# A change to a kernel

A Trainium2 kernel in Tile for eight cores. Each change is traced through the code before it is run; then its result is given, and at the end why.

## The inputs

From the reference program:

~~~python
D_MODEL = 1024
BATCH = 1
SEQ = 512
DEPTH = 2
N_HEADS_A = 8
D_COMP_A = 32
D_V_A = 2 * D_COMP_A
WIDTH_A = N_HEADS_A * D_V_A
ROPE_DIMS = D_COMP_A // 4
ROPE_THETA = 500000.0
Q_BLOCK = 128
WIDTH_B = 512
CONV_WIDTH = 31
N_GROUPS_C = 4
GROUP_C = 128
WIDTH_C = N_GROUPS_C * GROUP_C
N_BRANCH = 3
IN_WIDTH = 3 * WIDTH_A + 2 * WIDTH_B + WIDTH_C
D_FF = -(-8 * D_MODEL // (3 * 256)) * 256
EPS = 1e-6
kernel_name = 'hybrid_diffattn_conformer_fnet_gated'
_drawn_inputs = setup_float32
def setup_float32(seed: int = 0) -> dict:
    key = jax.random.key(0)
    ks = jax.random.split(key, 24)
    f32 = jnp.float32
    L, D = DEPTH, D_MODEL
    def nrm(k, shape, scale):
        return jax.random.normal(k, shape, f32) * scale
    return {
        'x': nrm(ks[0], (BATCH, SEQ, D), 1.0),
        'norm1_g': 1.0 + nrm(ks[1], (L, D), 0.02),
        'w_in': nrm(ks[2], (L, D, IN_WIDTH), D ** -0.5),
        'qnorm_g': 1.0 + nrm(ks[3], (L, D_COMP_A), 0.02),
        'knorm_g': 1.0 + nrm(ks[4], (L, D_COMP_A), 0.02),
        'lambda_q1': nrm(ks[5], (L, D_COMP_A), 0.1),
        'lambda_k1': nrm(ks[6], (L, D_COMP_A), 0.1),
        'lambda_q2': nrm(ks[7], (L, D_COMP_A), 0.1),
        'lambda_k2': nrm(ks[8], (L, D_COMP_A), 0.1),
        'subln_g': 1.0 + nrm(ks[9], (L, D_V_A), 0.02),
        'w_proj_a': nrm(ks[10], (L, WIDTH_A, D), WIDTH_A ** -0.5),
        'conv_w': nrm(ks[11], (L, CONV_WIDTH, WIDTH_B), CONV_WIDTH ** -0.5),
        'conv_b': nrm(ks[12], (L, WIDTH_B), 0.02),
        'conv_ln_g': 1.0 + nrm(ks[13], (L, WIDTH_B), 0.02),
        'conv_ln_b': nrm(ks[14], (L, WIDTH_B), 0.02),
        'w_proj_b': nrm(ks[15], (L, WIDTH_B, D), WIDTH_B ** -0.5),
        'w_proj_c': nrm(ks[16], (L, WIDTH_C, D), WIDTH_C ** -0.5),
        'w_gate': nrm(ks[17], (L, D, N_BRANCH * D), D ** -0.5),
        'b_gate': nrm(ks[18], (L, N_BRANCH * D), 0.02),
        'w_out': nrm(ks[19], (L, D, D), D ** -0.5),
        'norm2_g': 1.0 + nrm(ks[20], (L, D), 0.02),
        'w_ffn_in': nrm(ks[21], (L, D, 2 * D_FF), D ** -0.5),
        'w_ffn_out': nrm(ks[22], (L, D_FF, D), D_FF ** -0.5),
    }
def setup_float32(seed=0):
    import zlib
    import numpy as np
    out = dict(_drawn_inputs(seed))
    spreads = {}
    factors = {'qnorm_g': 4.694,
     'knorm_g': 6.361,
     'lambda_k2': 3.086,
     'subln_g': 4.676,
     'conv_b': 3.154,
     'conv_ln_g': 5.307,
     'conv_ln_b': 5.81,
     'b_gate': 8.0,
     'norm2_g': 3.223}
    for name, (base, spread) in spreads.items():
        noise = np.random.default_rng([zlib.crc32(name.encode()), seed]).standard_normal(out[name].shape)
        drawn = base * np.exp(spread * noise) if base else spread * noise
        out[name] = __import__('jax').numpy.asarray(drawn.astype(out[name].dtype))
    for name, factor in factors.items():
        out[name] = (out[name] * factor).astype(out[name].dtype)
    return out
def setup_inputs():
    return {k: jnp.asarray(v).astype(jnp.bfloat16) for k, v in setup_float32(0).items()}
~~~

## The kernel

This version passes the check below. Parts that the changes do not touch are left out, as marked.

~~~python
import math
import numpy as np
import ml_dtypes
import concourse.bass as bass
from concourse import mybir
AF = mybir.ActivationFunctionType
ALU = mybir.AluOpType
AX = mybir.AxisListType
BF = mybir.dt.bfloat16
F32 = mybir.dt.float32
I32 = mybir.dt.int32
EPS = 1e-6
E = mybir.EngineType
S = 512
NC_ = 2
T = S // NC_
NB = T // 128
# ... lines 18 to 22 left out
def _consts():
    b16 = ml_dtypes.bfloat16
    ident = np.eye(128)
# ... lines 26 to 29 left out
    cb = np.concatenate([ident, ones, eye2, np.cos(ang), -np.sin(ang), np.repeat(np.eye(2), 64, axis=0)], axis=1).astype(b16)
# ... lines 31 to 43 left out
def kernel(tc, ins, outs):
# ... lines 45 to 52 left out
    V, A, PE, GP = nc.vector, nc.scalar, nc.tensor, nc.gpsimd
    with tc.sbuf_pool(name="w", bufs=1) as wp, tc.sbuf_pool(name="wk", bufs=2) as wk, tc.sbuf_pool(name="w1", bufs=1) as w1, \
            tc.psum_pool(name="mm", bufs=3) as pmm, \
            tc.psum_pool(name="at", bufs=3) as pat, tc.psum_pool(name="po", bufs=1) as ppo, tc.psum_pool(name="sm", bufs=1) as psm_, \
            tc.manual_schedule(engines={E.PE, E.Pool, E.DVE, E.Activation}):
        def mm_t(shape, dt=F32):
            return pmm.tile(shape, dt, name="mm", tag="mm")
        def at_t(shape, dt=F32):
            return pat.tile(shape, dt, name="at", tag="at")
        def sm_t(shape, dt=F32):
            return psm_.tile(shape, dt, name="sm", tag="sm")
        rb = {}
        for l in range(2):
            for c in range(NC_):
# ... lines 67 to 71 left out
        for c in range(NC_):
            rb["x3", c] = wp.tile([128, 8, T], BF, name=f"r_x3{c}")
            rb["s3", c] = wp.tile([128, 8, NB], F32, name=f"r_s3{c}")
        NSEM = 2 * (5 * NC_ + 2 + NC_) + 3 * NC_ + 8
        with tc.collective(replica_groups=G8, shared_outs=[t[:] for t in {id(t): t for t in rb.values()}.values()], sems=NSEM) as cc:
            sem_it = iter(cc.sems)
            def xchg(dst, src, **kw):
                sm = next(sem_it)
                inc = cc.remote_dma_broadcast_einops(dst, src, remote_sem=sm, **kw)
                cc.wait_inc(sm, inc, acquire=[dst])
            x = ins["x"]
            xts = [wk.tile([128, NB, 1024], BF, name=f"xt{i}", tag="ao") for i in range(2)]
            xv = x[0].rearrange("(b p) f -> p b f", p=128)
            own = bass.ds(pid * 128, 128)
            own64 = bass.ds(pid * 64, 64)
            def ld(**kw):
                hold(nc.sync.dma_start(**kw))
            gd = GP.dma_start
            W = [{}, {}]
            held = []
            def hold(dma):
                for after in held:
                    tc.add_manual_dep(dma.ins, after.ins.name, mybir.DependencyInfo(mybir.DependencyClass.Sync, mybir.DependencyReason.DATA), reason="load order")
            def load_win(l):
                w = W[l]["win"] = wp.tile([128, 8, 448], BF, name=f"win{l}", tag="win")
                wv = ins["w_in"][l].rearrange("(k p) f -> p k f", p=128)
                for i in range(5):
# ... lines 99 to 104 stand in the diff
            def load_wg(l):
                w = W[l]["wg"] = wp.tile([128, 8, 384], BF, name=f"wg{l}", tag="wg")
                wv = ins["w_gate"][l].rearrange("(k p) f -> p k f", p=128)
                for b in range(3):
                    ld(out=w[:, :, 128 * b:128 * b + 128], in_=wv[:, :, bass.ds(pid * 128 + 1024 * b, 128)])
            def load_proj(l):
                w = W[l]
                w["wab"] = wp.tile([128, 8, 128], BF, name=f"wab{l}", tag="wab")
                w["wc"] = wp.tile([128, 4, 128], BF, name=f"wc{l}", tag="wc")
                ld(out=w["wab"][0:64], in_=ins["w_proj_a"][l].rearrange("(k p) f -> p k f", p=64)[:, :, own])
                ld(out=w["wab"][64:128], in_=ins["w_proj_b"][l].rearrange("(k p) f -> p k f", p=64)[:, :, own])
                ld(out=w["wc"][:], in_=ins["w_proj_c"][l].rearrange("(k p) f -> p k f", p=128)[:, :, own])
            def load_wo(l):
                w = W[l]["wo"] = wp.tile([128, 8, 128], BF, name=f"wo{l}", tag="wo")
                ld(out=w[:], in_=ins["w_out"][l].rearrange("(k p) f -> p k f", p=128)[:, :, own])
            def load_wfi(l):
                w = W[l]["wfi"] = wp.tile([128, 8, 704], BF, name=f"wfi{l}", tag="wfi")
                wv = ins["w_ffn_in"][l].rearrange("(k p) f -> p k f", p=128)
                ld(out=w[:, :, 0:FC], in_=wv[:, :, bass.ds(pid * FC, FC)])
                ld(out=w[:, :, FC:2 * FC], in_=wv[:, :, bass.ds(pid * FC + DFF, FC)])
            def load_wfo(l):
                w = W[l]["wfo"] = wp.tile([128, 3, 1024], BF, name=f"wfo{l}", tag="wfo")
                wv = ins["w_ffn_out"][l]
                ld(out=w[:, 0:2, :], in_=wv[bass.ds(pid * FC, 256), :].rearrange("(i p) f -> p i f", p=128))
# ... lines 129 to 134 stand in the diff
            cbt = wp.tile([128, 578], BF, name="cbt")
            ld(out=xts[0][:], in_=xv[:, 0:NB, :])
            ld(out=cbt[:], in_=cbd[:, :])
            ld(out=smg[:], in_=ins["norm1_g"][0].rearrange("(k p) -> k p", p=128))
            ident, ones = cbt[:, 0:128], cbt[:, 128:256]
            eye2 = cbt[:, 256:320]
            CcT, nScT = cbt[:, 320:448], cbt[:, 448:576]
            hsel = cbt[:, 576:578]
            load_win(0)
            cosd_t = wp.tile([128, 64], F32, name="cosd_t")
            ld(out=cosd_t[:], in_=cfd[:, :])
            cosd = cosd_t[:].rearrange("p (b t e) -> p b t e", b=4, t=2)
            kT = wp.tile([128, 2, 512], BF, name="kT")
            qT = wp.tile([128, 2, 512], BF, name="qT")
            GP.memset(kT[96:97, :, :], 1.0)
            vt = wp.tile([128, 4, 72], BF, name="vt")
            GP.memset(vt[:, :, 64:65], 1.0)
            gpad = wp.tile([128, 544], BF, name="gpad")
            GP.memset(gpad[:], 0.0)
# ... lines 154 to 173 stand in the diff
            load_wo(0)
            def run(g, n=10 ** 6):
                for _ in range(n):
                    if next(g, None) is None:
                        break
            def later(n, g):
                for _ in range(n):
                    yield 1
                yield from g
            def steps(g, n):
                for _ in range(n):
                    if next(g, None) is None:
                        return
                    yield 1
# ... lines 188 to 190 left out
            def par(*gens):
                gens = list(gens)
                while gens:
                    gens = [g for g in gens if next(g, None) is not None]
# ... lines 195 to 205 left out
            def hilo(h, cols, n, scale):
                V.tensor_scalar(h[:, 0, :], cols, scale, None, op0=ALU.mult)
                yield 1
                V.scalar_tensor_tensor(h[:, 1, :], cols, scale, h[:, 0, :], op0=ALU.mult, op1=ALU.subtract)
# ... lines 210 to 212 left out
            def spread(ps, h, b, P):
                for i in range(2):
                    PE.matmul(ps, h[:, i, b:b + 1].to_broadcast([128, P]), ident, start=(i == 0), stop=(i == 1))
            def bcast(h, n, dst):
                ps = sm_t([128, n * 128])
                for b in range(n):
                    spread(ps[:, b * 128:(b + 1) * 128], h, b, 128)
                A.activation(dst, ps[:], AF.Copy)
# ... lines 221 to 225 left out
            def busy(ps, n):
                N = ps.shape[-1]
                for _ in range(n):
                    PE.matmul(ps, wz[:, 0:128], wz[:, 0:N], start=True, stop=True)
            psd = mm_t([128, 512])
            busy(psd[:], 8)
            psg = sm_t([128, 8], BF)
            PE.transpose(psg[:], smg[:], ident[0:8, 0:8])
            g1 = wp.tile([128, 8], F32, name="g1")
            V.tensor_copy(g1[:], psg[:])
# ... lines 236 to 238 left out
            rbc0 = wp.tile([128, 512], F32, name="rbc0")
            wq_hi = w1.tile([128, 8, 128], BF, name="wq_hi")
            wq_lo = w1.tile([128, 8, 128], BF, name="wq_lo")
            w0 = W[0]["win"]
            def x_in(c):
                for h in range(2):
                    ps = at_t([128, 4, T], BF)
                    for k in range(4):
                        for b in range(NB):
                            PE.transpose(ps[:, k, b * 128:(b + 1) * 128], xts[c][:, b, (4 * h + k) * 128:(4 * h + k + 1) * 128], ident)
# ... lines 249 to 267 stand in the diff
                PE.matmul(prow[:], ones[0:1, :], rowq[:], start=True, stop=True)
                for l in range(2):
                    V.tensor_copy(gqk[:, l].rearrange("p (a b) e -> p a b e", a=2),
                                  prow[:].rearrange("p (a l e) -> p l a e", a=2, l=2)[:, l].unsqueeze(2).to_broadcast([128, 2, 2, 32]))
            smT = wp.tile([128, 32], F32, name="smT")
            smh = wp.tile([128, 32], F32, name="smh")
            nlam = wp.tile([128, 2], F32, name="nlam")
            sgt = wp.tile([128, 2, 64], F32, name="sgt")
            dgw = []
            def small_params():
                psm = sm_t([128, 32], BF)
                PE.transpose(psm[:], sm[:], ident[0:32, 0:32])
# ... lines 280 to 284 left out
            GP.memset(taps[64:128, :, 15:16], 0.0)
            def tap_params():
                pt = sm_t([128, 2, 31])
                for h in range(2):
                    PE.matmul(pt[64 * h:64 * h + 64].rearrange("p l t -> p (l t)"), cwt[:], ident[0:62, 0:62], start=True, stop=True)
                V.tensor_scalar(taps[0:64], pt[0:64, :, 0:31:2], 0.5, None, op0=ALU.mult)
                V.tensor_scalar(taps[64:128, :, 0:15], pt[64:128, :, 1:31:2], 0.5, None, op0=ALU.mult)
            def tap_diag(l):
                d = wp.tile([128, 16, 64], BF, name=f"dgw{l}")
                GP.tensor_tensor(d[:], eye2.unsqueeze(1).to_broadcast([128, 16, 64]),
                                 taps[:, l, :].unsqueeze(2).to_broadcast([128, 16, 64]), op=ALU.mult)
                dgw.append(d)
            def lam_params():
                prow = mm_t([128, 384])
                PE.matmul(prow[:], ones[0:1, :], row[:], start=True, stop=True)
# ... lines 300 to 310 left out
                V.tensor_tensor(nlam[:], lame[:, 2:4], lame[:, 0:2], op=ALU.subtract)
# ... lines 312 to 315 left out
            xo = [wk.tile([128, T], F32, name=f"xo0_{c}", tag=f"xr{c}") for c in range(NC_)]
            def x_own():
                ps = sm_t([128, 512], BF)
                for b in range(4):
                    PE.transpose(ps[:, b * 128:(b + 1) * 128], xo_tok[:, b, :], ident)
                for c in range(NC_):
                    A.activation(xo[c][:], ps[:, c * T:(c + 1) * T], AF.Copy)
            xq = [rb["x3", c][:] for c in range(NC_)]
            xin = [rb["x2", 0, c][:] for c in range(NC_)]
            vxc = [vx[:, c * NB:(c + 1) * NB] for c in range(NC_)]
            rsc = [rs0[:, c * NB:(c + 1) * NB] for c in range(NC_)]
            rbc = [rbc0[:, c * T:(c + 1) * T] for c in range(NC_)]
            xown = [xo[c][:] for c in range(NC_)]
            def qk_in(l, c):
                w, X = W[l], xq[c]
                P1 = mm_t([128, NB, 128])
                for b in range(NB):
                    for k in range(8):
                        lt = X[:, k, b * 128:(b + 1) * 128]
                        if l == 0:
                            PE.matmul(P1[:, b, :], lt, wq_hi[:, k, :], start=(k == 0), stop=False)
                            PE.matmul(P1[:, b, :], lt, wq_lo[:, k, :], start=False, stop=(k == 7))
                        else:
                            PE.matmul(P1[:, b, :], lt, w["win"][:, k, 0:128], start=(k == 0), stop=(k == 7))
                return P1
            def qk_sq(P1):
                sq = wk.tile([128, NB, 128], F32, name="qk_sq")
                A.activation(sq[:], P1[:], AF.Square)
                return sq
            def qk_chain(l, c, P1, sq, qk3):
                b0 = c * NB
                t1 = wk.tile([128, NB, 4, 32], F32, name="qk_t1")
                ra = wk.tile([128, NB, 4, 8], F32, name="ra")
                rb_ = wk.tile([128, NB, 4, 8], F32, name="rbb")
                cw = cosd[:, b0:b0 + NB]
                def rope():
                    V.tensor_tensor(ra[:], t1[:, :, :, 0:8], cw[:, :, 0].unsqueeze(2).to_broadcast([128, NB, 4, 8]), op=ALU.mult)
                    yield 1
                    V.tensor_tensor(rb_[:], t1[:, :, :, 0:8], cw[:, :, 1].unsqueeze(2).to_broadcast([128, NB, 4, 8]), op=ALU.mult)
                    yield 1
                    V.tensor_tensor(t1[:, :, :, 0:4], ra[:, :, :, 0:4], rb_[:, :, :, 4:8], op=ALU.subtract)
                    yield 1
                    V.tensor_tensor(t1[:, :, :, 4:8], ra[:, :, :, 4:8], rb_[:, :, :, 0:4], op=ALU.add)
                    yield 1
                V.tensor_tensor(t1[:], P1[:].rearrange("p b (g e) -> p b g e", g=4),
                                gqk[:, l].unsqueeze(1).to_broadcast([128, NB, 4, 32]), op=ALU.mult)
                yield 1
                ms = wk.tile([128, NB, 4], F32, name="qk_ms")
                V.tensor_reduce(ms[:], sq[:].rearrange("p b (g e) -> p b g e", g=4), axis=AX.X, op=ALU.add)
                yield 1
                r = rope()
                run(r, 1)
                V.tensor_scalar(ms[:], ms[:], 1.0 / 32, None, op0=ALU.mult)
                run(r, 1)
                V.scalar_tensor_tensor(ms[:], vxc[c].unsqueeze(2).to_broadcast([128, NB, 4]), EPS, ms[:], op0=ALU.mult, op1=ALU.add)
                run(r, 1)
                yield 1
                rq = wk.tile([128, NB * 4], F32, name="rq")
                for _ in rsqrt(ms[:].rearrange("p b g -> p (b g)"), rq[:], NB * 4):
                    run(r, 1)
                    yield 1
                qf = wk.tile([128, NB * 4, 32], F32, name="qf")
                V.tensor_tensor(qf[:], t1[:].rearrange("p b g e -> p (b g) e"), rq[:].unsqueeze(2).to_broadcast([128, NB * 4, 32]), op=ALU.mult)
                yield 1
                qfv = qf[:].rearrange("p (b g) e -> p b g e", g=4)
                A.activation(qk3[:, :, :, 0:32], qfv, AF.Copy)
                A.activation(qk3[:, :, 0:2, 64:96], qfv[:, :, 0:2], AF.Copy)
                A.activation(qk3[:, :, 2:4, 32:64], qfv[:, :, 2:4], AF.Copy)
                yield 1
                V.tensor_tensor(qk3[:, :, 0:2, 32:64], qfv[:, :, 0:2], qk3[:, :, 0:2, 0:32], op=ALU.subtract)
                V.tensor_tensor(qk3[:, :, 2:4, 64:96], qfv[:, :, 2:4], qk3[:, :, 2:4, 0:32], op=ALU.subtract)
                yield 1
            def q3_t(c):
                return wk.tile([128, NB, 4, 96], BF, name=f"qk3{c}", tag="qk3")
            def tk(c, qk3):
                for t_, dstT in ((1, kT), (0, qT)):
                    pk = at_t([128, 2, T], BF)
                    for j in range(2):
                        for b in range(NB):
                            PE.transpose(pk[0:96, j, b * 128:(b + 1) * 128], qk3[:, b, 2 * t_ + j, :], ident)
                    if t_:
                        V.tensor_copy(dstT[0:96, :, c * T:(c + 1) * T], pk[0:96])
                    else:
                        A.activation(dstT[0:96, :, c * T:(c + 1) * T], pk[0:96], AF.Copy)
            def v_in(l, c):
                w, X = W[l], xin[c]
                Pv = mm_t([128, NB, 64])
# ... lines 403 to 406 left out
            def v_post(c, Pv):
                V.tensor_tensor(vt[:, c * NB:(c + 1) * NB, 0:64], Pv[:], rsc[c].unsqueeze(2).to_broadcast([128, NB, 64]), op=ALU.mult)
            def glu_pe(l, c):
                w, X = W[l], xin[c]
                P3 = mm_t([128, T])
# ... lines 412 to 423 left out
            def four_in(l, c):
                four_act(c, four_pe(l, c))
            def four_pe(l, c):
                w, X = W[l], xin[c]
                P2 = mm_t([128, NB, 128])
                for b in range(NB):
                    for k in range(8):
                        PE.matmul(P2[:, b, :], X[:, k, b * 128:(b + 1) * 128], w["win"][:, k, 320:448], start=(k == 0), stop=(k == 7))
                return P2
            def four_act(c, P2):
                rs, b0 = rsc[c], c * NB
                for b in range(NB):
                    A.activation(ft[:, b0 + b, :], P2[:, b, :], AF.Copy, scale=rs[:, b:b + 1])
            def conv(l, cvs):
                P4 = mm_t([128, T])
                busy(P4[:], 3)
# ... lines 440 to 443 left out
                cv = w1.tile([128, T], F32, name="cv")
# ... lines 445 to 449 left out
                A.activation(cv[:], P4[:], AF.Identity, bias=cbias)
                cvs.append((cv, cvb, cq))
            def conv_stat(l, cvb, cq):
                pst = sm_t([128, NB, 2, 2])
# ... lines 454 to 463 left out
            def fourier(l):
                P5 = mm_t([128, 512])
# ... lines 466 to 471 left out
                P6 = mm_t([128, 256])
# ... lines 473 to 477 left out
            def ln_chain(l):
# ... lines 479 to 485 left out
                lrm = wk.tile([128, 8], F32, name="ln_m")
                V.tensor_tensor(lv[:], rv[:, :, 0], rv[:, :, 0], op=ALU.mult)
                yield 1
                V.tensor_tensor(lv[:], rv[:, :, 1], lv[:], op=ALU.subtract)
                yield 1
                V.tensor_scalar(lv[:], lv[:], 0.0, EPS, op0=ALU.max, op1=ALU.add)
                yield 1
                yield from rsqrt(lv[:], lrm[:, 0:4], 4)
                V.tensor_tensor(lrm[:, 4:8], rv[:, :, 0], lrm[:, 0:4], op=ALU.mult)
                yield 1
# ... lines 496 to 502 stand in the diff
                yn = w1.tile([128, T], F32, name="yn")
                V.tensor_tensor(yn[:], cv[:], ps[:, 0, :], op=ALU.mult)
                yield 1
                V.tensor_tensor(yn[:], yn[:], ps[:, 1, :], op=ALU.subtract)
                yield 1
                V.tensor_scalar(yn[:], yn[:], smh[:, 19 + l:20 + l], smh[:, 21 + l:22 + l], op0=ALU.mult, op1=ALU.add)
                yt = w1.tile([128, T], F32, name="yt")
                A.activation(yt[:], yn[:], AF.Tanh)
                yield 1
                for c in range(NC_):
                    p = slice(64 * c, 64 * c + 64)
                    V.scalar_tensor_tensor(pay_ab[c][64:128, :], yt[p, :], 1.0, yn[p, :], op0=ALU.add, op1=ALU.mult)
                    yield 1
            def attn_s(c, b, mx, pool):
                for j in range(2):
                    pS = pool([128, 512])
                    PE.matmul(pS[:], qT[0:96, j, (c * NB + b) * 128:(c * NB + b + 1) * 128], kT[0:96, j, :], start=True, stop=True)
                    V.tensor_reduce(mx[:, j, b:b + 1], pS[:], axis=AX.X, op=ALU.max)
                    yield 1
            def attn_m(c, mx):
                V.tensor_scalar(mxt[c][:, :, 0], mx[:].rearrange("p j b -> p (j b)"), -1.0, None, op0=ALU.mult)
                pq = sm_t([128, 2, T], BF)
                for j in range(2):
                    for b in range(NB):
                        PE.transpose(pq[96:128, j, b * 128:(b + 1) * 128], mxt[c][:, j * NB + b, :], ident)
# ... lines 528 to 530 left out
            def attn_e(c, j, nb=0):
                pe_ = wk.tile([128, 4, T], BF, name=f"pexp{j}")
                for kp in range(2):
                    pT = at_t([128, 2, T])
                    if kp == 0:
                        busy(pT[:].rearrange("p a f -> p (a f)"), nb)
# ... lines 537 to 541 left out
            def attn_pv(c, j, pe_, po):
                for b in range(NB):
                    for kb in range(4):
                        PE.matmul(po[:, b, j, 0:65], pe_[:, kb, b * 128:(b + 1) * 128], vt[:, kb, 0:65], start=(kb == 0), stop=(kb == 3))
            def attn_n(l, c, po, ab_):
                rsm = wk.tile([128, NB, 2], F32, name="rsm")
                V.reciprocal(rsm[:], po[:, :, :, 64])
# ... lines 549 to 552 left out
                V.tensor_tensor(aa[:], po[:, :, :, 0:64], rsm[:].unsqueeze(3).to_broadcast([128, NB, 2, 64]), op=ALU.mult)
# ... lines 554 to 562 left out
                V.tensor_tensor(a1[:], a0[:], sgt[:, l].unsqueeze(1).to_broadcast([128, NB, 64]), op=ALU.mult)
# ... lines 564 to 568 left out
                V.tensor_tensor(ab_[:], a1[:], ar[:].unsqueeze(2).to_broadcast([128, NB, 64]), op=ALU.mult)
                yield 1
            def attn_out(l, c, ab_):
                pa = (sm_t if c else at_t)([128, T], BF)
                for b in range(NB):
                    PE.transpose(pa[0:64, b * 128:(b + 1) * 128], ab_[:, b, :], ident)
# ... lines 575 to 577 left out
            def gate_pe(l, c, br, nb=0, po=False):
                P7 = ppo.tile([128, T], F32, name="po", tag="po") if po else at_t([128, T])
                busy(P7[:], nb)
# ... lines 581 to 592 left out
            def proj_c(l, c):
                yc = mm_t([128, T])
# ... lines 595 to 601 left out
            def proj(l, c):
                w = W[l]
                rab = rb["ab", l, c]
                ya, yb = mm_t([128, T]), mm_t([128, T])
# ... lines 606 to 619 left out
            def wout(l, c, P8):
                for R in range(8):
                    PE.matmul(P8[:], W[l]["wo"][:, R, :], rb["mg", l, c][:, R, :], start=(R == 0), stop=(R == 7))
                xo2 = wk.tile([128, T], F32, name=f"xo2_{l}{c}", tag=f"xr{c}")
                V.scalar_tensor_tensor(xo2[:], P8[:], 0.5, xown[c], op0=ALU.mult, op1=ALU.add)
                x2p = wk.tile([128, T], BF, name="x2p")
                A.activation(x2p[:], xo2[:], AF.Copy, scale=smT[:, 9 + l:10 + l])
                xchg(rb["x2", l, c][:], x2p[:], repeat="R p f -> S p R f")
                return xo2
# ... lines 629 to 632 left out
            def stat(xsq, dst, pool=sm_t):
# ... lines 634 to 653 left out
            def ffn_in(l, c, i, nb=0):
                X, w = rb["x2", l, c], W[l]["wfi"]
                M = 128 if i < 2 else 96
                pg = (at_t if c else mm_t)([128, 2, T])
                busy(pg[:].rearrange("p a f -> p (a f)"), nb)
                for j in range(2):
                    for k in range(8):
                        o = j * FC + i * 128
                        PE.matmul(pg[0:M, j, :], w[:, k, o:o + M], X[:, k, :], start=(k == 0), stop=(k == 7))
                return pg
            def ffn_act(i, mid, pg, r2h):
                M = 128 if i < 2 else 96
                zh = wk.tile([128, T], F32, name="zh")
                V.tensor_tensor(zh[0:M], pg[0:M, 0, :], r2h[0:M, :], op=ALU.mult)
                zt = wk.tile([128, T], F32, name="zt")
                A.activation(zt[0:M], zh[0:M], AF.Tanh)
                yield 1
                V.scalar_tensor_tensor(zt[0:M], zt[0:M], 1.0, zh[0:M], op0=ALU.add, op1=ALU.mult)
                yield 1
                V.tensor_tensor(mid[0:M, i, :], zt[0:M], pg[0:M, 1, :], op=ALU.mult)
                yield 1
            def ffn_out(l, c, mid, last=[]):
                w = W[l]["wfo"]
                ao = wk.tile([128, 8, T] if l == 0 else [128, NB, 8, 128], BF, name=f"ao{l}", tag="ao")
                for q in range(4):
                    pf = (mm_t, at_t)[q % 2]([128, 512])
# ... lines 680 to 701 left out
            def ffn_sum(l, c):
                l3 = mm_t([128, T])
                for R in range(8):
                    PE.matmul(l3[:], ident, rb["a2", l, c][:, R, :], start=(R == 0), stop=(R == 7))
                return l3
            def next_x(c, l3, r2h, xo2):
                l4 = wk.tile([128, T], F32, name="l4")
                V.scalar_tensor_tensor(l4[:], l3[:], 2.0, r2h[:], op0=ALU.mult, op1=ALU.mult)
                x3 = wk.tile([128, T], F32, name=f"x3o_{c}", tag=f"xr{c}")
                V.tensor_tensor(x3[:], l4[:], xo2[:], op=ALU.add)
                x3p = wk.tile([128, T], BF, name="x3p")
# ... lines 713 to 727 stand in the diff
                    PE.matmul(l3[:], ident, rb["a2", 1, c][:, R, b * 128:(b + 1) * 128], start=(R == 0), stop=(R == 7))
                fo = wk.tile([128, 128], BF, name="fo")
                V.scalar_tensor_tensor(fo[:], l3[:], r2[:, b:b + 1], xk[:, b, :], op0=ALU.mult, op1=ALU.add)
                rfo = rb["mg", 1, c][:].rearrange("p r f -> p (r f)").rearrange("p (b r f) -> p b r f", b=NB, r=8)[:, b]
                xchg(rfo, fo[:], repeat="R p f -> S p R f")
                t0 = c * T + b * 128
                outs_q.append((t0, rfo))
            def flush(after=None):
                for t0, rfo in outs_q:
                    d = nc.sync.dma_start(out=out[0, t0:t0 + 128, :], in_=rfo.rearrange("p r f -> p (r f)"))
# ... lines 738 to 742 left out
            def mixers(l, gl1, fill):
                mx = [wk.tile([128, 2, NB], F32, name=f"mx{c}") for c in range(2)]
                run(attn_s(0, 0, mx[0], at_t))
                gl1()
                run(attn_s(0, 1, mx[0], at_t))
                if fill:
                    fill()
                cvs = []
                cg = conv(l, cvs)
                run(cg, 9)
# ... lines 753 to 759 stand in the diff
                pe0 = attn_e(0, 0)
                pe1 = attn_e(0, 1)
                pq = attn_m(1, mx[1])
                ln = ln_chain(l)
                attn_r(1, pq)
                run(ln, 6)
                po0 = ppo.tile([128, NB, 2, 72], F32, name="po", tag="po")
# ... lines 767 to 787 stand in the diff
                f6 = fourier(l)
                run(f6, 1)
                gs = [(0, 0), (0, 1), (0, 2), (1, 0)] if l == 0 else [(1, 0), (1, 1), (1, 2)]
                P7 = [gate_pe(l, *gs[0])]
                run(n1, 3)
                run(f6, 1)
                run(la, 1)
                send_ab(l, 0)
                run(f6)
                P7 += [gate_pe(l, c, br, po=(i == 3)) for i, (c, br) in enumerate(gs) if i]
                run(n1, 1)
                run(la)
# ... lines 800 to 815 left out
            def layer_tiles():
                return (w1.tile([128, 4, 128], BF, name="ft"), [w1.tile([128, T], BF, name=f"pay_ab{c}") for c in range(NC_)],
                        [w1.tile([128, 3, T], F32, name=f"gts{c}") for c in range(NC_)])
            def second_half(l):
                vr = [vr_t(f"{l}2{c}") for c in range(2)]
                xo2, sq = [], []
                P8 = [mm_t([128, T]) for c in range(2)]
                busy(P8[0][:], 4)
                xo2.append(wout(l, 0, P8[0]))
                sq.append(stat_sq(xo2[0][:]))
                busy(P8[1][:], 8)
# ... lines 827 to 832 stand in the diff
                stat(sq[1], rb["s2", l, 1], at_t)
                if l == 0:
# ... lines 835 to 849 stand in the diff
                fo = ffn_out(l, 0, mids[0])
# ... lines 851 to 857 stand in the diff
                if l:
                    run(A1[0], 2)
                    run(A1[1], 1)
                    run(A1[0])
                    final(0, 0, vr[0][1], xk[0])
                    run(A1[1])
                    final(0, 1, vr[0][1], xk[0])
                else:
                    par(A1[0], later(1, A1[1]))
                l3 = ffn_sum(l, 0) if l == 0 else None
# ... lines 868 to 902 stand in the diff
                v_post(0, Pv0)
# ... lines 904 to 915 stand in the diff
                v_post(1, v_in(0, 1))
                run(lam)
            mixers(0, glu1, fill0)
            x_own()
            xo2, vr, r2h, mids, _, l3 = second_half(0)
            x3 = [next_x(0, l3, r2h[0], xo2[0])]
            fo = ffn_out(0, 1, mids[1])
            run(fo, 2)
            stat(stat_sq(x3[0][:]), rb["s3", 0])
            run(fo)
# ... lines 926 to 929 left out
            P1 = [qk_in(1, 0)]
            sq = [qk_sq(P1[0])]
            q3 = [q3_t(0), q3_t(1)]
# ... lines 933 to 936 left out
            qc = qk_chain(1, 0, P1[0], sq[0], q3[0])
            par(rc, steps(qc, 9))
            l3 = ffn_sum(0, 1)
            x3.append(next_x(1, l3, r2h[1], xo2[1]))
            sq3 = stat_sq(x3[1][:])
            rbc.append(rstd_b(vr3[0][2], "30")[:])
            run(qc, 3)
            four_in(1, 0)
            stat(sq3, rb["s3", 1])
            load_proj(1)
            load_wo(1)
# ... lines 948 to 965 stand in the diff
            for br in (1, 2):
                gate_post(1, 0, br, P70[br - 1])
            g1_ = glu_a(1, gl1)
            tk(1, q3[1])
            xown = [x3[0][:], x3[1][:]]
            def fill1():
                v_post(1, Pv1)
            mixers(1, lambda: glu_b(1, *g1_), fill1)
            xo2, vr, r2h, mids, xk, l3 = second_half(1)
            flush()
            run(ffn_out(1, 1, mids[1]))
            for b in range(NB):
                final(1, b, vr[1][1], xk[1])
            flush()
~~~

## The check

Each version is built for the chip and then run in the instruction-level simulator with its race detector on. The run must end, and the outputs must be finite and agree with the reference within bounds. A version can fail by a data race, a semaphore race, a deadlock, NaN or inf, wrong values, a read of memory that it has not written, or a refusal by the build. The simulator fills memory that was never written with NaN and refuses most reads of bytes that still belong to an earlier tile. Tile gives a tile its slot at its first write; tiles of one tag take their slots in the order in which the code first writes them, while other ready work may be reordered; a deadlock over slots is found when the kernel is built.

## Change 1, to the kernel above

~~~diff
--- before.py
+++ after.py
@@ -99,6 +99,7 @@
                     ld(out=w[:, :, 64 * i:64 * i + 64], in_=wv[:, :, bass.ds(pid * 64 + 512 * i, 64)])
                     if i == 1 and l == 0:
                         ld(out=xts[1][:], in_=xv[:, NB:2 * NB, :])
+                        ld(out=cwt[:], in_=ins["conv_w"].rearrange("l t c -> (l t) c")[:, own64])
                         ld(out=rowq[:, 0:64], in_=ins["qnorm_g"].rearrange("l e -> (l e)").unsqueeze(0))
                         ld(out=rowq[:, 64:128], in_=ins["knorm_g"].rearrange("l e -> (l e)").unsqueeze(0))
                 ld(out=w[:, :, 320:448], in_=wv[:, :, bass.ds((pid // 2) * 128 + 2560, 128)])
@@ -129,6 +130,7 @@
                 ld(out=w[0:96, 2, :], in_=wv[bass.ds(pid * FC + 256, 96), :])
             sm = wp.tile([32, 128], BF, name="smalls")
             V.memset(sm[:], 0.0)
+            cwt = wp.tile([62, 64], BF, name="cwt")
             smg = wp.tile([8, 128], BF, name="smg")
             rowq = wp.tile([1, 128], BF, name="rowq")
             row = wk.tile([1, 384], BF, name="row", tag="l2")
@@ -154,20 +156,18 @@
             mxt = [wp.tile([128, 2 * NB, 32], BF, name=f"mxt{i}") for i in range(2)]
             for i in range(2):
                 GP.memset(mxt[i][:], 0.0)
-            cwt = wp.tile([62, 64], BF, name="cwt")
-            gd(out=cwt[:], in_=ins["conv_w"].rearrange("l t c -> (l t) c")[:, own64])
-            gd(out=row[:, 0:128], in_=ins["subln_g"].rearrange("l e -> (l e)").unsqueeze(0))
-            for i, n in enumerate(["lambda_q1", "lambda_k1", "lambda_q2", "lambda_k2"]):
-                gd(out=row[:, 128 + 64 * i:192 + 64 * i], in_=ins[n].rearrange("l e -> (l e)").unsqueeze(0))
-            gd(out=sm[17:19, 64:128], in_=ins["conv_b"][:, own64])
-            gd(out=sm[19:21, 64:128], in_=ins["conv_ln_g"][:, own64])
-            gd(out=sm[21:23, 64:128], in_=ins["conv_ln_b"][:, own64])
-            gd(out=sm[8:9, :], in_=ins["norm1_g"][1:2, own])
-            gd(out=sm[9:11, :], in_=ins["norm2_g"][:, own])
-            gd(out=sm[11:17, :], in_=ins["b_gate"].rearrange("l (b f) -> (l b) f", b=3)[:, own])
             tab = wp.tile([128, 4, 512], BF, name="tab")
             xo_tok = wk.tile([128, 4, 128], BF, name="xo_tok", tag="l2")
+            ld(out=row[:, 0:128], in_=ins["subln_g"].rearrange("l e -> (l e)").unsqueeze(0))
+            for i, n in enumerate(["lambda_q1", "lambda_k1", "lambda_q2", "lambda_k2"]):
+                ld(out=row[:, 128 + 64 * i:192 + 64 * i], in_=ins[n].rearrange("l e -> (l e)").unsqueeze(0))
             ld(out=tab[:], in_=tabd[bass.ds(pid % 2, 1), :, :].rearrange("o p f -> p (o f)").rearrange("p (b f) -> p b f", b=4))
+            ld(out=sm[17:19, 64:128], in_=ins["conv_b"][:, own64])
+            ld(out=sm[19:21, 64:128], in_=ins["conv_ln_g"][:, own64])
+            ld(out=sm[21:23, 64:128], in_=ins["conv_ln_b"][:, own64])
+            ld(out=sm[8:9, :], in_=ins["norm1_g"][1:2, own])
+            ld(out=sm[9:11, :], in_=ins["norm2_g"][:, own])
+            ld(out=sm[11:17, :], in_=ins["b_gate"].rearrange("l (b f) -> (l b) f", b=3)[:, own])
             load_wg(0)
             load_proj(0)
             ld(out=xo_tok[:], in_=xv[:, :, own])
@@ -249,19 +249,19 @@
                     V.tensor_copy(rb["x3", c][:, 4 * h:4 * h + 4, :], ps[:])
             def x_g(c, ks):
                 for k in ks:
-                    if c and k < 6:
+                    if c:
                         GP.tensor_scalar(rb["x2", 0, c][:, k, :], rb["x3", c][:, k, :], g1[:, k:k + 1], None, op0=ALU.mult)
                     else:
                         A.activation(rb["x2", 0, c][:, k, :], rb["x3", c][:, k, :], AF.Copy, scale=g1[:, k:k + 1])
-            def x_stat(c):
-                for b in range(NB):
+            def x_stat(c, bs=range(NB)):
+                for b in bs:
                     junk = wk.tile([128, 1024], BF, name="junk", tag="l1")
                     A.activation(junk[:], xts[c][:, b, :], AF.Square, accum_out=vxp[:, c * NB + b:c * NB + b + 1])
             def x_vx(c):
                 V.tensor_scalar(vx[:, c * NB:(c + 1) * NB], vxp[:, c * NB:(c + 1) * NB], 1.0 / 1024, EPS, op0=ALU.mult, op1=ALU.add)
             def w_hilo(k):
                 A.activation(wq_hi[:, k, :], w0[:, k, 0:128], AF.Copy, scale=g1[:, k:k + 1])
-                V.scalar_tensor_tensor(wq_lo[:, k, :], w0[:, k, 0:128], g1[:, k:k + 1], wq_hi[:, k, :], op0=ALU.mult, op1=ALU.subtract)
+                (GP if k in (2, 5, 7) else V).scalar_tensor_tensor(wq_lo[:, k, :], w0[:, k, 0:128], g1[:, k:k + 1], wq_hi[:, k, :], op0=ALU.mult, op1=ALU.subtract)
             gqk = wp.tile([128, 2, 4, 32], F32, name="gqk")
             def gqk_in():
                 prow = sm_t([128, 128])
@@ -496,7 +496,6 @@
                 yield from hilo(lnh, lrm[:], 8, 1.0)
             def ln_apply(l, cv):
                 ps = sm_t([128, 2, T])
-                busy(ps[:].rearrange("p a f -> p (a f)"), 1)
                 for i in range(2):
                     for b in range(4):
                         spread(ps[64 * (b // 2):64 * (b // 2) + 64, i, (b % 2) * 128:(b % 2) * 128 + 128], lnh, 4 * i + b, 64)
@@ -713,15 +712,18 @@
                 i = A.activation(x3p[:], x3[:], AF.Copy, scale=smT[:, 8:9])
                 xchg(rb["x3", c][:], x3p[:], repeat="R p f -> S p R f")
                 return x3
-            def tok_x(c, xo2):
+            def tok_b(xo2):
                 xb = wk.tile([128, T], BF, name="xb")
                 A.activation(xb[:], xo2[:], AF.Copy)
-                px = sm_t([128, NB, 128], BF)
-                for b in range(NB):
-                    PE.transpose(px[:, b, :], xb[:, b * 128:(b + 1) * 128], ident)
-                xk = wk.tile([128, NB, 128], F32, name=f"xtk{c}")
+                return xb
+            def tok_x(xb):
+                px = ppo.tile([128, NC_, NB, 128], BF, name="po", tag="po")
+                for c in range(NC_):
+                    for b in range(NB):
+                        PE.transpose(px[:, c, b, :], xb[c][:, b * 128:(b + 1) * 128], ident)
+                xk = wk.tile([128, NC_, NB, 128], F32, name="xtk", tag="rbx")
                 A.activation(xk[:], px[:], AF.Copy)
-                return xk
+                return [xk[:, c] for c in range(NC_)]
             def final(c, b, r2, xk):
                 l3 = (at_t if b else mm_t)([128, 128])
                 for R in range(8):
@@ -753,7 +755,10 @@
                 pq = attn_m(0, mx[0])
                 attn_r(0, pq)
                 run(attn_s(1, 0, mx[1], at_t))
-                run(attn_s(1, 1, mx[1], mm_t))
+                P2 = four_pe(l, 1) if l == 0 else None
+                run(attn_s(1, 1, mx[1], at_t))
+                if l == 0:
+                    four_act(1, P2)
                 run(cg)
                 cv, cvb, cq = cvs[0]
                 conv_stat(l, cvb, cq)
@@ -767,21 +772,16 @@
                 attn_pv(0, 0, pe0, po0)
                 attn_pv(0, 1, pe1, po0)
                 pe0 = attn_e(1, 0, 2)
-                P2 = four_pe(l, 0) if l == 0 else None
                 ab0 = wk.tile([128, NB, 64], BF, name="attb")
                 ab1 = wk.tile([128, NB, 64], BF, name="attb")
                 n0 = attn_n(l, 0, po0, ab0)
                 par(steps(n0, 5), ln)
-                if l == 0:
-                    four_act(0, P2)
                 pe1 = attn_e(1, 1)
-                if l == 0:
-                    four_in(l, 1)
+                la = ln_apply(l, cv)
                 po1 = ppo.tile([128, NB, 2, 72], F32, name="po", tag="po")
+                run(n0, 4)
+                par(n0, steps(la, 3))
                 attn_pv(1, 0, pe0, po1)
-                run(n0)
-                la = ln_apply(l, cv)
-                run(la, 3)
                 attn_pv(1, 1, pe1, po1)
                 attn_out(l, 0, ab0)
                 n1 = attn_n(l, 1, po1, ab1)
@@ -827,6 +827,7 @@
                 stat(sq[0], rb["s2", l, 0])
                 xo2.append(wout(l, 1, P8[1]))
                 sq.append(stat_sq(xo2[1][:]))
+                xb = [tok_b(xo2[c]) for c in range(2)] if l else None
                 mids = [wk.tile([128, 3, T], BF, name=f"mid{c}") for c in range(2)]
                 pg0 = ffn_in(l, 0, 0, 2)
                 run(rstd(rb["s2", l, 0], vr[0][0], vr[0][1], vr[0][2], 0.5))
@@ -835,15 +836,20 @@
                     load_win(1)
                     load_wg(1)
                 r2h = [rstd_b(vr[0][2], f"{l}20")]
+                xk = tok_x(xb) if l else None
                 r1 = rstd(rb["s2", l, 1], vr[1][0], vr[1][1], vr[1][2], 0.5)
                 pg1 = ffn_in(l, 0, 1)
-                A0 = [ffn_act(0, mids[0], pg0, r2h[0]), ffn_act(1, mids[0], pg1, r2h[0])]
+                A0 = [ffn_act(i, mids[0], pg, r2h[0]) for i, pg in ((0, pg0), (1, pg1))]
                 run(A0[0], 1)
-                par(A0[0], r1)
+                par(A0[0], steps(r1, 2))
                 pg2 = ffn_in(l, 0, 2)
+                A0.append(ffn_act(2, mids[0], pg2, r2h[0]))
                 run(A0[1], 1)
+                run(r1, 3)
+                par(A0[1], r1)
+                run(A0[2], 1)
                 r2h.append(rstd_b(vr[1][2], f"{l}21"))
-                par(A0[1], ffn_act(2, mids[0], pg2, r2h[0]))
+                run(A0[2])
                 pg0 = ffn_in(l, 1, 0)
                 a0 = ffn_act(0, mids[1], pg0, r2h[1])
                 run(a0, 1)
@@ -851,7 +857,6 @@
                 run(fo, 2)
                 run(a0)
                 run(fo)
-                xk = [tok_x(c, xo2[c]) for c in range(2)] if l else None
                 pg1 = ffn_in(l, 1, 1)
                 pg2 = ffn_in(l, 1, 2)
                 A1 = [ffn_act(1, mids[1], pg1, r2h[1]), ffn_act(2, mids[1], pg2, r2h[1])]
@@ -868,35 +873,38 @@
                 return xo2, vr, r2h, mids, xk, l3
             ft, pay_ab, gts = layer_tiles()
             x_in(0)
-            x_stat(0)
-            x_vx(0)
+            x_stat(0, [0])
             for k in range(8):
                 w_hilo(k)
+            x_stat(0, [1])
+            x_vx(0)
             gqk_in()
             x_in(1)
-            x_stat(1)
-            x_vx(1)
             h0 = hl_t(4)
             xr = chain(rsqrt(vx[:], rs0[:], 4), hilo(h0, rs0[:], 4, 1.0))
             P1 = [qk_in(0, 0)]
-            tap_params()
             sq = [qk_sq(P1[0])]
+            x_g(1, range(8))
+            x_stat(1)
             x_g(0, range(4))
             P1.append(qk_in(0, 1))
             q3 = [q3_t(0), q3_t(1)]
             qc = [qk_chain(0, 0, P1[0], sq[0], q3[0])]
+            run(qc[0], 6)
+            x_vx(1)
             par(steps(qc[0], 6), xr)
+            tap_params()
             sq.append(qk_sq(P1[1]))
             qc.append(qk_chain(0, 1, P1[1], sq[1], q3[1]))
             x_g(0, range(4, 8))
             bcast(h0, 4, rbc0[:])
             lam = lam_params()
             run(lam, 1)
-            x_g(1, range(6))
             tap_diag(0)
             tap_diag(1)
             Pv0 = v_in(0, 0)
             gl0 = glu_pe(0, 0)
+            P2_0 = four_pe(0, 0)
             def glu0():
                 g0 = glu_a(0, gl0)
                 yield 1
@@ -904,12 +912,12 @@
                 yield 1
                 glu_b(0, *g0)
             par(qc[0], qc[1], later(4, steps(lam, 1)), later(9, glu0()))
-            x_g(1, range(6, 8))
             tk(0, q3[0])
             small_params()
+            four_act(0, P2_0)
+            tk(1, q3[1])
             gl1 = glu_pe(0, 1)
             g1_ = glu_a(1, gl1)
-            tk(1, q3[1])
             def glu1():
                 glu_b(1, *g1_)
             def fill0():
@@ -948,18 +956,19 @@
             run(qc)
             P70 = [gate_pe(1, 0, 0)]
             tk(0, q3[0])
+            P1.append(qk_in(1, 1))
+            sq.append(qk_sq(P1[1]))
             rc = rstd(rb["s3", 1], *vr3[1], 1.0)
             run(rc, 2)
+            qc = qk_chain(1, 1, P1[1], sq[1], q3[1])
+            run(qc, 1)
             g0 = glu_a(0, gl0)
             run(gz(1, 0, P70))
             v_post(0, Pv0)
             glu_b(0, *g0)
-            P1.append(qk_in(1, 1))
-            sq.append(qk_sq(P1[1]))
             gl1 = glu_pe(1, 1)
             Pv1 = v_in(1, 1)
             P70 = [gate_pe(1, 0, br) for br in (1, 2)]
-            qc = qk_chain(1, 1, P1[1], sq[1], q3[1])
             par(rc, qc)
             rbc.append(rstd_b(vr3[1][2], "31")[:])
             four_in(1, 1)
~~~

### Trace

1. The hunks in order.
- `load_win(0)`: `cwt` load added on `nc.sync`.
- `cwt` is allocated earlier, still `[62, 64]` BF.
- Twelve Pool loads (`row`, `sm`, `cwt`) become `ld`.
- `x_g(1, ...)` goes wholly to Pool, `x_stat` takes a block list, and `wq_lo` for k=2,5,7 goes to Pool.
- `ln_apply` loses its `busy`.
- `tok_x` splits into `tok_b` and one joint `tok_x`, with PSUM tag `po` and SBUF tag `rbx`.
- `mixers`: `four_pe(0,1)` moves up, `attn_s(1,1)` takes `at`, and `la` starts earlier.
- `second_half`: `A0` and `r1` are reinterleaved and `xk` comes earlier.
- Layer-0 start: `x_vx`, `tap_params`, `four_pe(0,0)` and `tk(1)` move.
- Layer 1: `qk_in(1,1)` moves up.

2. Loads. Is `cwt` bound when `load_win(0)` runs? It is allocated beside `sm`, before that call. `rowq` is bound there too, and `row` follows it. The inputs are BF and so are the destinations, so no load casts; the Trainium skill's DMA page ties casting to GpSimd, and nothing here needs that. The `sm` loads follow `V.memset(sm[:], 0.0)` over the same bytes, an overlap that Tile orders. The rows 8:9, 9:11, 11:17, 17:19, 19:21 and 21:23 are as before. `row` and then `xo_tok` are first written in tag `l2`, two slots, in that order. Each reader (`tap_params`, `lam_params`, `small_params`) comes later in the code.

3. Pool work. `scalar_tensor_tensor` on Pool takes SBUF `w0`, `g1` and `wq_hi` and writes SBUF `wq_lo`; no PSUM operand appears, which is the rule the PSUM page states for GpSimd. The Trainium skill does not list this operation by name for Pool, so legality keeps a small doubt. `wq_hi` comes from ACT, a cross-engine edge that Tile draws. `x_g(1)` for k=6,7 uses the form already printed for k<6.

4. Statistics. `x_stat(0,[0])` writes `vxp` column 0, `x_stat(0,[1])` column 1, and then `x_vx(0)` reads 0:2. Does `run(qc[0], 6)` read `vx` too early? Its third step reads `vxc[0]`, already written. `vxc[1]` and `rsqrt(vx[:])` are used only after `x_vx(1)`: `xr` holds `rsqrt`, which is iterated elsewhere as a generator, and it first advances in the `par` after `x_vx(1)`. The definition of `chain` is left out.

5. `mm`, three slots, layer 0. The order is `psd`, P1[0], P1[1], `prow`, Pv0, gl0, P2_0. `prow` takes `psd`'s slot and Pv0 takes P1[0]'s (its chain read and square are earlier). gl0 needs a third slot, either P1[1]'s, freed by the first step of `qc[1]` in the following `par`, or `prow`'s. P2_0 is the new seventh tile. Could PE stop there for ever? Its slot comes free from `prow`, from P1[1], or from Pv0 and gl0 through `glu0`. The printed chain steps in that `par` use DVE and ACT, and `bcast(h0, 4, ...)` stands before P2_0 on PE, so no printed step there waits for P2_0. Later PE work, `tk(0)`, follows. The middle lines of `lam_params` are left out.

6. After that, `four_act(0, P2_0)` frees its slot before `glu_pe(0,1)`. In `mixers(0)`, `fill()` uses Pv for c=1, `conv` holds P4, and `four_pe(0,1)` holds P2 beside it. gl1 is freed by `glu_a(1, gl1)` before `mixers(0)`, and `prow` by `run(lam, 1)`. Three slots suffice. `ft` receives blocks 0,1 from the first `four_act` and 2,3 from the second, both before `fourier`; layer 1 fills it through `four_in`.

7. Remote reuse of `rb["x2",0,c]`. Would a moved read meet a peer's broadcast? The projections now read earlier than before, and peers broadcast `x2p` only after `wout`, which consumes the gathered `mg`. The local `mg` follows the Fourier and gate work that uses those reads. The exposure shrinks.

8. `ln_apply` without `busy`. Does `spread` leave holes in `ps`? For b=0,1 it writes partitions 0:64, columns 0:128 and 128:256; for b=2,3 partitions 64:128, the same columns; both for i=0 and 1. All 128×2×256 elements are written. Each pair opens with start and closes before the next, so the PSUM page's hazard of two open groups in one zero region is absent.

9. Order around `la`. `par(steps(n0, 5), ln)` exhausts `ln`, so `lnh` is complete. `steps(la, 3)` advances three yields, equal to the old `run(la, 3)`. `n0` is exhausted there, before `attn_out(l, 0, ab0)`. `po1` is first written by `attn_pv(1, 0, ...)`, after the earlier steps of `n0` have read `po0`; those steps wait for no later PE work. The single `sm` bank of `la` is read by its two `yn` operations before any other `sm` tile is written.

10. `tok_x`. `px` is 2×2×128 BF = 1024 bytes, within a bank; four transposes fill it with even contiguous runs. In layer 1 `po` was last `po1`, drained by `n1`. Two `xb` tiles fit two slots. `xk` is 2×2×128 F32 = 2 KiB; `xk[:, c]` indexed `[:, b, :]` matches `final`.

11. Tag `rbx`. Its other users, if any, are left out, `rstd_b` perhaps among them. If `rstd_b` shares it, layer 1 needs r2h[0], `xk`, r2h[1] in two slots, with `xk` live until `final`. r2h[1] would wait for the last read of r2h[0]. That read is the `zh` multiply of the third `ffn_act`, and `run(A0[2], 1)` stands before `r2h.append`. Its pg2 matmuls also precede. No cycle forms even in that case.

12. `second_half` counts. pg0, pg1 and pg2 take three `mm` slots after P8. `zh`/`zt`: A0[0] finishes before A0[1] starts, and A0[1] before A0[2]. `r1` gets 2, then 3, then is exhausted by `par(A0[1], r1)` before the second `rstd_b`.

13. Layer 1. `qk_in(1,1)` takes a third `mm` slot beside Pv0 and gl0. `run(qc, 1)` reads P1[1], so its slot is free for `four_in(1,1)` beside gl1 and Pv1. `x3,1` was exchanged in `next_x(1, ...)` earlier. Step 3 of the chain follows four steps of `rc`; for c=0 the printed `par` guarantees three, so `vx` should be present.

14. Weighing: no fault was met. The riskiest new access is `xk` in tag `rbx`, closed by `run(A0[2], 1)` if `rstd_b` shares the tag; next is P2_0 in `mm`, closed by slots that come free without later PE work. The doubt left is in the Pool instruction and left-out lines. The forecast is a pass.

Verdict before the run: it passes the check (chance of passing: 84 in 100).

### Result

The version was refused by the build.

~~~text
ValueError: I-274: Engine Pool is invalid for TensorScalarPtr instruction. Must be DVE. A scalar_tensor_tensor runs only on the Vector engine (DVE), and the compiler refuses the program. Use nc.vector.scalar_tensor_tensor
~~~

## Trying a fix

Step 3 of the trace had the right line but left it as a small doubt. The message's TensorScalarPtr on Engine Pool is the scalar_tensor_tensor of `w_hilo`, sent to GP for k in (2, 5, 7), and it must be DVE. No other printed scalar_tensor_tensor leaves V.

~~~diff
--- before.py
+++ after.py
@@ -262,5 +262,5 @@
             def w_hilo(k):
                 A.activation(wq_hi[:, k, :], w0[:, k, 0:128], AF.Copy, scale=g1[:, k:k + 1])
-                (GP if k in (2, 5, 7) else V).scalar_tensor_tensor(wq_lo[:, k, :], w0[:, k, 0:128], g1[:, k:k + 1], wq_hi[:, k, :], op0=ALU.mult, op1=ALU.subtract)
+                V.scalar_tensor_tensor(wq_lo[:, k, :], w0[:, k, 0:128], g1[:, k:k + 1], wq_hi[:, k, :], op0=ALU.mult, op1=ALU.subtract)
             gqk = wp.tile([128, 2, 4, 32], F32, name="gqk")
             def gqk_in():
~~~

All eight `wq_lo` writes return to the Vector engine, the form that the passing kernel used, so this refusal cannot recur. The line brings no tile, no count and no new operand. The risk is a second fault that the early refusal hid: P2_0 as the seventh `mm` tile, `xk` in tag `rbx`, or the order of `po` tiles. The trace found no cycle in these, but left-out lines keep a doubt. Chance of passing: 80 in 100.

The patched version passed the check.

The run confirms that the refusal is gone and that the check passes with the rest of change 1 in place; the patched version was not run on a chip. The patch cures the fault by issuing the operation on the engine that accepts it. It gives up the move of `wq_lo` to Pool for k = 2, 5 and 7. The printed code shows no other line to mend, and no run tested the other hunks alone.

## Why change 1 failed

The deciding rule is that this operation belongs to one engine, whatever its operands, their memory or the schedule. The rule comes from the build's message. Before the change, `w_hilo` met it by calling `V.scalar_tensor_tensor` for each of the eight k, and the Pool work in `x_g` and `tap_diag` used `tensor_scalar` and `tensor_tensor` instead.

On a chip. The build refuses this version, so no program exists and nothing reaches a chip.

The trace in hindsight. Step 3 went wrong. It stood on the right line, checked that the operands lie in SBUF, and let that weigh for legality; whether Pool can run this operation at all was left as "a small doubt", which step 14 carried into a pass. Memory legality and engine legality are separate checks. The printed code hinted at the second: in the kernel before the change the printed `scalar_tensor_tensor` calls are on `V`, while the printed Pool compute calls are `memset`, `tensor_scalar` and `tensor_tensor`. That is no proof, but it marked the line as the only new kind of Pool instruction in the change, with nothing printed to support it. The patched version has none.

To carry over. When a change moves an instruction to another engine, check that the engine accepts that kind of instruction, apart from whether it can reach the operands' memory; a `scalar_tensor_tensor` must stay on the Vector engine.
